# A change to a kernel

A Trainium2 kernel in raw Bass. Each change is traced through the code before it is run; then its result is given, and at the end why.

## The inputs

From the reference program:

~~~python
D_MODEL = 1024
BATCH = 1
SEQ = 1024
DEPTH = 1
N_MEM = 256
ATTN_HEADS = 8
ATTN_KV_HEADS = 2
ATTN_HEAD_DIM = 64
ATTN_WIDTH = ATTN_HEADS * ATTN_HEAD_DIM
ATTN_KV_WIDTH = ATTN_KV_HEADS * ATTN_HEAD_DIM
WINDOW = 128
BLOCK = 128
RET_HEADS = 4
RET_HEAD_DIM = 128
RET_WIDTH = RET_HEADS * RET_HEAD_DIM
RET_CHUNK = 128
MIX_WIDTH = ATTN_WIDTH + RET_WIDTH
IN_COLS = ATTN_WIDTH + 2 * ATTN_KV_WIDTH + 4 * RET_WIDTH
XA_HEADS = 4
XA_HEAD_DIM = D_MODEL // XA_HEADS
D_FF = -(-(8 * D_MODEL) // (3 * 256)) * 256
ROPE_THETA = 10000.0
EPS = 1e-6
kernel_name = "hybrid_swa_retention_memxattn_block"
_drawn_inputs = setup_inputs
def setup_inputs(seed: int = 0) -> dict:
    key = jax.random.key(seed)
    ks = jax.random.split(key, 24)
    f32 = jnp.float32
    def w(k, shape, fan_in):
        return jax.random.normal(k, shape, f32) * (fan_in ** -0.5)
    def gain(k, n):
        return 1.0 + 0.05 * jax.random.normal(k, (DEPTH, n), f32)
    base = 1.0 - jnp.exp2(-5.0 - jnp.arange(RET_HEADS, dtype=f32))
    base_logit = jnp.log(base / (1.0 - base))
    return {
        "x": jax.random.normal(ks[0], (BATCH, SEQ, D_MODEL), f32),
        "mem": jax.random.normal(ks[1], (BATCH, N_MEM, D_MODEL), f32),
        "norm_mix_pre": gain(ks[2], D_MODEL),
        "norm_mix_post": gain(ks[3], D_MODEL),
        "w_in": w(ks[4], (DEPTH, D_MODEL, IN_COLS), D_MODEL),
        "attn_sink": 0.5 * jax.random.normal(ks[5], (DEPTH, ATTN_HEADS), f32),
        "attn_out_norm": gain(ks[6], ATTN_WIDTH),
        "ret_decay_fwd": base_logit[None] + 0.1 * jax.random.normal(ks[7], (DEPTH, RET_HEADS), f32),
        "ret_decay_bwd": base_logit[None] + 0.1 * jax.random.normal(ks[8], (DEPTH, RET_HEADS), f32),
        "ret_gn": gain(ks[9], RET_WIDTH),
        "w_out": w(ks[10], (DEPTH, MIX_WIDTH, D_MODEL), MIX_WIDTH),
        "norm_xa_pre": gain(ks[11], D_MODEL),
        "norm_xa_post": gain(ks[12], D_MODEL),
        "norm_mem": gain(ks[13], D_MODEL),
        "xa_wq": w(ks[14], (DEPTH, D_MODEL, D_MODEL), D_MODEL),
        "xa_wkv": w(ks[15], (DEPTH, D_MODEL, 2 * D_MODEL), D_MODEL),
        "xa_wo": w(ks[16], (DEPTH, D_MODEL, D_MODEL), D_MODEL),
        "norm_ffn_pre": gain(ks[17], D_MODEL),
        "norm_ffn_post": gain(ks[18], D_MODEL),
        "ffn_w_gu": w(ks[19], (DEPTH, D_MODEL, 2 * D_FF), D_MODEL),
        "ffn_w_down": w(ks[20], (DEPTH, D_FF, D_MODEL), D_FF),
    }
def setup_inputs(seed=0):
    import zlib
    import numpy as np
    out = dict(_drawn_inputs(seed))
    spreads = {}
    factors = {'attn_sink': 8.0, 'ret_gn': 2.868}
    for name, (base, spread) in spreads.items():
        noise = np.random.default_rng([zlib.crc32(name.encode()), seed]).standard_normal(out[name].shape)
        drawn = base * np.exp(spread * noise) if base else spread * noise
        out[name] = __import__('jax').numpy.asarray(drawn.astype(out[name].dtype))
    for name, factor in factors.items():
        out[name] = (out[name] * factor).astype(out[name].dtype)
    return out
~~~

## The kernel

This version passes the check below. Parts that the changes do not touch are left out, as marked.

~~~python
from contextlib import ExitStack
import concourse.bass as bass
from concourse import mybir
import numpy as np
F32 = mybir.dt.float32
F32R = mybir.dt.float32r
ALU = mybir.AluOpType
ACT = mybir.ActivationFunctionType
AX = mybir.AxisListType
P = 128
D = 1024
S = 1024
NT = S // P
NK = D // P
# ... lines 15 to 18 left out
RH, RD = 4, 128
# ... lines 20 to 25 left out
C_RK, C_RV, C_RG = C_RQ + RH * RD, C_RQ + 2 * RH * RD, C_RQ + 3 * RH * RD
IN_COLS = C_RG + RH * RD
ZP = 8
ZW = IN_COLS // ZP
# ... lines 30 to 32 left out
RING = 4
NC = DFF // P
NG = NC // 2
U_Z = 0
U_O = U_Z + ZP * NK
U_KV = U_O + 2 * NK
U_Q = U_KV + 4 * NK
U_XO = U_Q + 7 * RING
# ... lines 41 to 74 left out
    return ACT_EV["h2"] + 6 * c + t + 1 + (4 if c >= 2 else 0)
def h2_turned(t):
    return TURNED["h2"] + 2 * t + (4 if t >= 4 else 0)
# ... lines 78 to 85 stand in the diff
    return (min(n + 2, NT) - max(n - 1, 0)) * P
def host_constants():
# ... lines 88 to 96 left out
    decay = np.concatenate([np.maximum(diff, 0), np.maximum(-diff, 0),
                            np.broadcast_to(np.concatenate([i + 1, P - i]), (P, 2 * P))], 1).astype(np.float32)
# ... lines 99 to 106 left out
def build(nc, x, mem, norm_mix_pre, norm_mix_post, w_in, attn_sink, attn_out_norm, ret_decay_fwd,
# ... lines 108 to 110 left out
    with ExitStack() as ctx:
        def sb(name, shape, dt=F32):
            return ctx.enter_context(nc.sbuf_tensor(name, shape, dt))
        def sem(name):
            return ctx.enter_context(nc.semaphore(name))
        def overlay(*layouts):
            made = {}
            for n, layout in enumerate(layouts):
# ... lines 119 to 124 left out
        R = overlay(
            [("raw_a", [P, 4, 512], F32), ("wz", [P, 1, 2, 512], F32R), ("gate", [P, 2, 512], F32),
# ... lines 127 to 136 stand in the diff
        st6 = tables[:, (RH + 3) * P:].rearrange("p (n c) -> p n c", c=6)
        squares = tables[:, 0:D]
        gain_a = sb("gain_a", [P, D])
        gain_b = sb("gain_b", [P, D])
        zero = sb("zero", [P, 1])
# ... lines 142 to 180 left out
               sm[:, :, :, :].rearrange("p a b c -> p (a b c)")[:, NT * 2 * RD:NT * 2 * RD + NT * P].rearrange(
                   "p (n i) -> p n i", n=NT)]
# ... lines 183 to 188 stand in the diff
            [("z_2", [P, NT, IN_COLS], F32), ("junk_d", [P, 1536], F32), ("qtab_1", [P, RH, 2, P], F32),
             ("powers", [P, 4 * P], F32)],
            [("z_4", [P, NT, IN_COLS], F32), ("part", [P, NT, 512], F32)],
# ... lines 192 to 202 left out
            [("tok_t2", [P, 2, 4, 512], F32R), ("ws", [P, 4, 2, 512], F32R), ("tok_t4", [P, 2, 4, 512], F32R),
             ("tok_t3", [P, 2, 4, 512], F32R), ("raw_b", [P, 4, 512], F32), ("ev", [P, 4, 512], F32),
             ("fa", [P, 4, 512], F32), ("fs", [P, 4, 512], F32), ("wa", [P, 2, 2, 512], F32R)],
            [("wd_11", [P, 12, 512], F32), ("yf", [P, NT, D], F32), ("x1_6", [P, 2, D], F32),
             ("right_b", [P, 2, 2, 512], F32R), ("x1_7", [P, 2, D], F32), ("x1_8", [P, 4, D], F32),
             ("left_b", [P, 2, 2, 512], F32R)],
# ... lines 209 to 214 stand in the diff
            Z[n] for n in ("m_hi", "m_lo", "mem_t", "pTx", "px", "qX", "x1", "y", "vM", "kM"))
        tok_t2, ws, tok_t3, fa, fs, raw_b, ev, tok_t4, wa = (
            Z[n] for n in ("tok_t2", "ws", "tok_t3", "fa", "fs", "raw_b", "ev", "tok_t4", "wa"))
        wd_11, yf, x1_6, right_b, x1_7, x1_8, left_b = (
            Z[n] for n in ("wd_11", "yf", "x1_6", "right_b", "x1_7", "x1_8", "left_b"))
        w0 = Z["w0"]
        tq_sum, tq_hi, tq_lo = Z["tq_sum"], Z["tq_hi"], Z["tq_lo"]
        wd_rest = H["wd_rest"]
        w_hi2, w_lo2 = Z["w_hi2"], Z["w_lo2"]
        w_hi3, w_lo3 = Z["w_hi3"], Z["w_lo3"]
        part = Z["part"]
# ... lines 226 to 233 left out
        w_loaded = [sem(f"w_loaded{i}") for i in range(RING)]
        w_first = [sem(f"w_first{i}") for i in range(RING)]
        w_rounded = sem("w_rounded")
# ... lines 237 to 243 stand in the diff
        tile_done = sem("tile_done")
        turned = sem("turned")
        act_ev = sem("act_ev")
# ... lines 247 to 250 left out
        band_in = sem("band_in")
        rope_in = sem("rope_in")
# ... lines 253 to 347 left out
        first_in = sem("first_in")
        y_gain = sem("y_gain")
# ... lines 350 to 355 stand in the diff
        win_v = w_in[0].rearrange("(k p) m -> k p m", p=P)
        wout_v = w_out[0].rearrange("(k p) m -> k p m", p=P)
        wkv_v = xa_wkv[0].rearrange("(k p) m -> k p m", p=P)
        wq_v = xa_wq[0].rearrange("(k p) m -> k p m", p=P)
        wo_v = xa_wo[0].rearrange("(k p) m -> k p m", p=P)
        wgu_v = ffn_w_gu[0].rearrange("(h k p) (two f) -> two h p k f", h=2, p=P, two=2)
# ... lines 362 to 367 stand in the diff
        def rows(v, lo=0, hi=None):
            return v[0:1, :].partition_broadcast(P) if hi is None else v[0:1, lo:hi].partition_broadcast(P)
        def bank(b, n=512):
            return ps[:, b, 0:n]
        def first_raw(k):
            return raw[:, k, 0:ZW] if k < RING else z[:, k - RING, 2 * D:2 * D + ZW]
# ... lines 374 to 382 stand in the diff
            kind, k = PRODUCTS_Q[n // RING], n % RING
            if kind in WEIGHT_SUMS:
                return w_sums[WEIGHT_SUMS.index(kind), k]
            i, j = int(kind[0]) - 1, int(kind[1]) - 1
            return wq_v[RING * j + k, :, i * 512:(i + 1) * 512]
# ... lines 388 to 394 left out
        GATE_LO, GATE_HI, UP_LO, UP_HI = range(4)
        def block_of(b):
            return b // 2, b % 2
        def raw_block(c, b):
            return (raw_a, raw_b)[c % 2][:, b, :]
# ... lines 400 to 472 left out
        def _(sp):
            def load(u, k, dst, src):
                sp.wait_ge(w_split, u + (k - RING + 1))
                sp.dma_start(dst, src).then_inc(w_loaded[k % RING], 16)
            def piece(u, view, cols, width):
                for k in range(NK):
                    load(u, k, raw[:, k % RING, 0:width], view[k, :, cols])
            sp.dma_start(z[:, 0, 0:D], x_v[0]).then_inc(x_in[0], 16)
            sp.dma_start(gain_a[:, :], rows(norm_mix_pre)).then_inc(ga_in, 16)
            for k in range(RING):
                sp.dma_start(first_raw(k), win_v[k, :, 0:ZW]).then_inc(w_loaded[k], 16)
            sp.dma_start(z[:, 1, 0:D], x_v[1]).then_inc(x_in[1], 16)
            for k in range(RING, NK):
# ... lines 486 to 501 stand in the diff
                i = n // RING - 2
# ... lines 503 to 530 stand in the diff
                sp.dma_start(x1[:, t, :], x1_rows[t]).then_inc(x_in[t], 16)
            for q in range(4):
                piece(U_XO + q * NK, wo_v, slice((q % 2) * 512, (q % 2 + 1) * 512), 512)
            def chunk_in(c):
                for b in (GATE_LO, GATE_HI, UP_LO, UP_HI) if c == 0 else (GATE_LO, UP_LO, GATE_HI, UP_HI):
                    if c == 0:
                        sp.wait_ge(w_split, U_F - RING + b + 1)
# ... lines 538 to 548 left out
                    two, half = block_of(b)
                    sp.dma_start(raw_block(c, b).rearrange("p (k f) -> p k f", k=4),
                                 wgu_v[two, half, :, :, c * P:(c + 1) * P]).then_inc(g_in[c % 2][b], 16)
            def rows_out(i, g, src, ready, n):
                sp.wait_ge(ready, n)
                sp.dma_start(f_rows[i, g], src).then_inc(f_saved[i], 16)
# ... lines 555 to 588 left out
            def down_in(name, dst, half, g0, g1, col):
                sp.dma_start(dst, wd_v[half, :, g0:g1, col:col + 512]).then_inc(d_in[name], 16)
# ... lines 591 to 602 left out
            for n, (name, g) in enumerate(pieces):
# ... lines 604 to 631 left out
        def _(pool):
            def split(u, u0, k, width, loads=None, hi=w_hi, lo=w_lo, used=None):
                s = k % RING
                w_used_up = u + (k - RING + 1) if used is None else used
                n = 16 * ((u0 + k) // RING)
                pool.wait_ge(w_loaded[s], n if loads is None else loads * 16 + n)
                pool.wait_ge(w_used, w_used_up)
                nc.gpsimd.tensor_tensor(hi[:, s, 0:width], raw[:, s, 0:width],
                                        zero[:, 0:1].broadcast_to([P, width]), ALU.add).then_inc(w_rounded, 1)
                pool.wait_ge(w_rounded, u + (k + 1 - (4 * NK if u0 >= U_Q else 0) - (RING if u0 > U_O else 0)))
                nc.gpsimd.tensor_tensor(lo[:, s, 0:width], raw[:, s, 0:width], hi[:, s, 0:width].bitcast(F32),
                                        ALU.subtract).then_inc(w_split, 1)
            pool.wait_ge(set_up, 1)
            for k in range(0, NK, 2):
# ... lines 646 to 649 left out
                nc.gpsimd.tensor_tensor(lo, first_raw(k), hi.bitcast(F32), ALU.subtract).then_inc(w_split, 2 if k else 1)
            def weight_sums(r, step):
# ... lines 652 to 658 stand in the diff
                    nc.gpsimd.tensor_tensor(a11, a21, a11, ALU.subtract).then_inc(summed_w, 1)
                elif step == 2:
                    pool.wait_ge(summed_w, done + 2)
# ... lines 662 to 676 stand in the diff
                pool.wait_ge(r_st, 2 * (h + 1))
                for f in range(2):
                    nc.gpsimd.tensor_tensor(qdec[f][:, h, :].rearrange("p (n i) -> p n i", n=NT),
                                            rqT[:, h, :].rearrange("p (n i) -> p n i", n=NT),
                                            qtab[:, h, f, :].unsqueeze(1).broadcast_to([P, NT, P]),
# ... lines 682 to 690 left out
            def low_part(k):
                pool.wait_ge(o_rounded, k - RING + 1)
                nc.gpsimd.tensor_tensor(w_lo[:, k % RING, :], raw[:, k % RING, :], w_hi[:, k % RING, :].bitcast(F32),
                                        ALU.subtract).then_inc(w_split, 1)
# ... lines 695 to 711 left out
                    split(u0 + NK, u0 + NK, k, 512, used=u0 + k + 1)
            output_units(U_O)
# ... lines 714 to 726 stand in the diff
                nc.gpsimd.tensor_tensor(w_lo[:, k, :], raw[:, k, :], w_hi[:, k, :].bitcast(F32),
                                        ALU.subtract).then_inc(w_split, 1)
            def xo_low(n):
                hi, lo = (w_hi2, w_lo2) if 3 * NK <= n < 3 * NK + RING else (w_hi, w_lo)
                pool.wait_ge(xo_rounded, n + 1)
                nc.gpsimd.tensor_tensor(lo[:, n % RING, :], raw[:, n % RING, :], hi[:, n % RING, :].bitcast(F32),
                                        ALU.subtract).then_inc(w_split, 1)
            for n in range(4 * NK):
                xo_low(n)
            def weight_sum_of(c, n):
                a, b, op = {1: (raw_block(c, UP_LO), raw_block(c, UP_HI), ALU.add),
# ... lines 738 to 751 left out
            def weight_low(c, j):
                src = {0: raw_block(c, GATE_LO), 1: raw_block(c, GATE_HI), 2: weight_sum[2], 3: weight_sum[1],
# ... lines 754 to 756 left out
                nc.gpsimd.tensor_tensor(lo, src, hi.bitcast(F32), ALU.subtract).then_inc(g_lo, 1)
# ... lines 758 to 817 left out
        def _(pe):
# ... lines 819 to 824 left out
            def product(u, nbanks, width, bank_free, operands, b0=0, nk=NK, done=tile_done, ready=None, between=lambda: None):
                for k in range(nk):
                    if k == RING:
                        between()
                    if ready is None:
                        pe.wait_ge(w_split, u + (k + 1))
# ... lines 831 to 910 left out
            for i in range(2 * len(groups)):
                src, steps = groups[i // 2]
# ... lines 913 to 1000 left out
            def outputs(h):
                pe.wait_ge(r_qd, 2 * h + 2)
                pe.wait_ge(r_scan, 14 * (h + 1))
                for n in range(NT):
# ... lines 1005 to 1017 left out
                    for i, (a, b) in enumerate(terms):
# ... lines 1019 to 1024 left out
            def half_product(k0, done0):
                for k in range(k0, k0 + 4):
                    pe.wait_ge(w_split, U_O + k + 1)
                    for t in range(NT):
                        if k == k0:
                            pe.wait_ge(dve_ev, done0 + t + 1)
                        last = three(ps[:, t, :], t_hi[:, k, t * P:(t + 1) * P], t_lo[:, k, t * P:(t + 1) * P],
                                     w_hi[:, k % RING, :], w_lo[:, k % RING, :], k == k0, k == k0 + 3)
# ... lines 1033 to 1052 left out
            def turn_mem(t):
# ... lines 1054 to 1056 left out
                turn_rows(m, lambda j: mem_t[:, m, j * P:(j + 1) * P], 2 * m,
                          lambda: pe.wait_ge(scaled, NT + m + 1),
                          lambda half: pe.wait_ge(act_ev, ACT_EV["o"] + 2 * m + half + 1))
            last_piece(U_O + NK, lambda t: pe.wait_ge(part_in, t + 1), w_hi2, w_lo2,
                       last_order=[*range(RING, NK), *range(RING)], behind=turn_mem)
            def turn_tile(stage, n0, t):
                def bank_free(half):
                    if t >= 2:
                        pe.wait_ge(dve_ev, DVE_EV[stage] + 2 * (t - 2) + half + 1)
                    if t in (4, 5):
                        pe.wait_ge(act_ev, kv_seen(1, 1) + 4 + 2 * (t - 4) + half + 1)
# ... lines 1068 to 1070 left out
            def turn_keys():
                pe.wait_ge(act_ev, kv_seen(1, 1))
                pe.wait_ge(dve_ev, DVE_EV["h2"] + 8)
                for i in range(4):
                    for j in range(4):
                        kt, mt = divmod(4 * i + j, NM)
# ... lines 1077 to 1086 stand in the diff
                        between=turn_keys if c == 2 else lambda: None)
                if c == 0:
                    pe.wait_ge(act_ev, ACT_EV["h2"])
                turn_tile("h2", NT + NM, 2 * c)
                turn_tile("h2", NT + NM, 2 * c + 1)
            def query_product(j):
# ... lines 1093 to 1097 left out
                for k in range(RING):
                    pe.wait_ge(w_split, U_Q + RING * j + k + 1)
                    if kind in ("S2", "S3", "22") and k % 2 == 0:
                        pe.wait_ge(tok_low, TOK_LOW + 2 * ("S2", "S3", "22").index(kind) + k // 2 + 1)
                    for m in range(4):
                        if k == 0:
                            if kind == "11":
                                pe.wait_ge(act_ev, kv_seen(2 + m // 2, m % 2))
# ... lines 1106 to 1118 left out
                        last = three(ps[:, b0 + m, :], w_hi[:, k, w], w_lo[:, k, w], high[:, k, :], low[:, k, :],
# ... lines 1120 to 1181 left out
            def quarter(q):
                u = U_XO + q * NK
                for k in range(NK):
                    if q == 2 and k >= RING:
                        turn_rows_h3(k - RING)
                    pe.wait_ge(w_split, u + k + 1)
# ... lines 1188 to 1229 left out
            def turn_sums(ns):
                for n in ns:
# ... lines 1232 to 1239 left out
                    src = sum_rows(n)
# ... lines 1241 to 1335 left out
        def _(act):
            def square_root(i, src, scratch, n, ready):
                ready()
                nc.scalar.activation(scratch, src, ACT.Square, accum_out=ss[:, i:i + 1]).then_inc(summed, 1)
# ... lines 1340 to 1342 left out
            def hi_parts(n, dst, col):
                for half in range(2):
                    act.wait_ge(turned, n + half + 1)
                    b = turn_bank(n + half)
                    nc.scalar.activation(dst[:, 4 * half:4 * half + 4, col:col + P],
                                         bank(b).rearrange("p (k i) -> p k i", k=4), ACT.Copy).then_inc(act_ev, 1)
            def tile_ready(stage, c, t, nbanks, u):
                if t < nbanks - 1:
                    act.wait_ge(tile_done, c * (nbanks - 1) + (TILES[stage] + t + 1))
                else:
                    act.wait_ge(w_used, u + NK)
# ... lines 1354 to 1358 left out
            def first_round(k):
                act.wait_ge((w_loaded if k < RING else w_first)[k % RING], 16)
                nc.scalar.activation(first_split(k)[0], first_raw(k), ACT.Copy).then_inc(w_rounded, 1)
            def first_out(t):
                tile_ready("z", 0, t, NT, U_Z)
                nc.scalar.activation(z[:, t, 0:ZW], bank(t % 4, ZW), ACT.Copy).then_inc(z0_out, 1)
# ... lines 1365 to 1382 left out
            act.dma_start(ropet[:, :], rope_tables).then_inc(rope_in, 16)
            act.dma_start(band[:, :], band_mask).then_inc(band_in, 16)
            act.dma_start(gain_b[:, 0:512], rows(attn_out_norm)).then_inc(gb_in, 16)
# ... lines 1386 to 1392 stand in the diff
            act.wait_ge(roped, ROPE_R)
            act.dma_start(powers[:, :], decay_powers).then_inc(pow_in, 16)
# ... lines 1395 to 1405 left out
            act.wait_ge(pow_in, 16)
            for h in range(RH):
# ... lines 1408 to 1413 stand in the diff
            for i in range(0, 26, 2):
                act.wait_ge(turned, TURNED["qk"] + i + 1)
                nc.scalar.activation(qk_dst(i), bank(i % 8), ACT.Copy).then_inc(act_ev, 1)
            act.wait_ge(act_ev, ACT_EV["qk"])
# ... lines 1418 to 1431 left out
            def copy_probs(s, j):
# ... lines 1433 to 1437 left out
                nc.scalar.activation(pTw[:, j, 0:nk], bank(4 + q % 3, nk), ACT.Copy).then_inc(w_pa, 1)
# ... lines 1439 to 1448 left out
            def decayed_values(h):
                act.wait_ge(r_kv, NT * h) if h else act.wait_ge(w_tr, G * steps)
                for f in range(2):
                    nc.scalar.activation(vdec[:, :, f, :], z[:, :, C_RV + h * RD:C_RV + (h + 1) * RD], ACT.Copy,
                                         scale=vtab[:, f * RH + h:f * RH + h + 1]).then_inc(r_vd, 1)
            def hi_half(t, half):
                n = TURNED["c"] + NT * half + t
                act.wait_ge(turned, n + 1)
                nc.scalar.activation(t_hi[:, 4 * half:4 * half + 4, t * P:(t + 1) * P],
                                     bank(turn_bank(n)).rearrange("p (k i) -> p k i", k=4), ACT.Copy).then_inc(act_ev, 1)
            def round_out(k):
                act.wait_ge(w_loaded[k % RING], 16 * ((U_O + k) // RING))
                act.wait_ge(w_used, U_O + k - RING + 1)
                nc.scalar.activation(w_hi[:, k % RING, :], raw[:, k % RING, :], ACT.Copy).then_inc(o_rounded, 1)
# ... lines 1463 to 1467 left out
            for h in range(RH):
# ... lines 1469 to 1472 left out
                for b in range(2):
                    act.wait_ge(r_y, NT * h + 4 * (b + 1))
                    nc.scalar.activation(z[:, 4 * b:4 * b + 4, C_RQ + h * RD:C_RQ + (h + 1) * RD],
                                         bank(6 + b).rearrange("p (n e) -> p n e", n=4), ACT.Copy).then_inc(r_yc, 1)
# ... lines 1477 to 1483 left out
            for t in range(NT):
# ... lines 1485 to 1488 left out
                nc.scalar.activation(part[:, t, :], bank(t), ACT.Copy).then_inc(part_out, 1)
# ... lines 1490 to 1505 left out
            rounds = 0
            def round_units(n):
                nonlocal rounds
                for _ in range(min(n, 4 * NK - rounds)):
                    u, slot = U_KV + rounds, (U_KV + rounds) % RING
# ... lines 1511 to 1516 stand in the diff
                    i = I_H2 + SEQ_H2.index((kind, t))
                    if kind == "post":
                        act.wait_ge(act_ev, ACT_EV["o"] + t + 1)
# ... lines 1520 to 1522 left out
            def mem_high(m):
                for half in range(2):
                    act.wait_ge(turned, TURNED["mem"] + 2 * m + half + 1)
                    nc.scalar.activation(m_hi[:, 4 * half:4 * half + 4, m * P:(m + 1) * P],
                                         bank(2 * m + half).rearrange("p (k i) -> p k i", k=4), ACT.Copy).then_inc(m_act, 1)
            def upper_out(t):
                tile_ready("o", 1, t, NT, U_O + NK)
                nc.scalar.activation(y[:, t, 512:1024], bank(t), ACT.Copy).then_inc(act_ev, 1)
# ... lines 1531 to 1552 left out
            def q_round(n):
                act.wait_ge(w_loaded[n % RING], 16 * ((U_Q + n) // RING))
                act.wait_ge(w_used, U_Q + n - RING + 1)
                nc.scalar.activation(w_hi[:, n % RING, :], raw[:, n % RING, :], ACT.Copy).then_inc(q_rounded, 1)
            for c in range(4):
                if c == 2:
                    for i in range(4):
                        act.wait_ge(turned, TURNED_K + i + 1)
                        nc.scalar.activation(kM[:, 2 * i:2 * i + 2, :], bank(4 + i).rearrange("p (k m) -> p k m", k=2),
                                             ACT.Copy).then_inc(act_ev, 1)
# ... lines 1563 to 1565 left out
                for t in range(NM):
                    if t == 0:
                        act.wait_ge(tile_done, TILES["kv"] + c + 1)
                    else:
                        act.wait_ge(w_used, U_KV + NK * (c + 1))
                    dst = kst if c < 2 else vM
                    nc.scalar.activation(dst[:, t, (c % 2) * 512:(c % 2 + 1) * 512], bank(2 * (c % 2) + t),
                                         ACT.Copy).then_inc(act_ev, 1)
# ... lines 1574 to 1589 left out
            def q_chunk(j, m):
                if m < 3:
                    act.wait_ge(q_done, Q_DONE + 3 * j + m + 1)
                else:
                    act.wait_ge(w_used, U_Q + RING * (j + 1))
            def q_copy(j, m):
                q_chunk(j, m)
                dst = qX[:, 4 + m, 0:512] if j == 0 else qX[:, m, 0:512]
                nc.scalar.activation(dst, bank(m), ACT.Copy).then_inc(q_copied, 1)
            def tok_round(i, h):
                n = 2 * i + h
                act.wait_ge(tok_summed, TOK_SUMMED + 3 * (n + 1))
                if i:
                    act.wait_ge(w_used, U_Q + RING * i)
                nc.scalar.activation(tok_sum_of(i, h)[0][0], tq_sum[:, 2 * h:2 * h + 2, :], ACT.Copy).then_inc(tok_high, 1)
# ... lines 1605 to 1628 left out
            def xo_round(n):
                act.wait_ge(w_loaded[n % RING], 16 * ((U_XO + n) // RING))
# ... lines 1631 to 1707 left out
            def weight_high(c, j):
                if j in (0, 1, 6):
                    b = {0: GATE_LO, 1: GATE_HI, 6: UP_HI}[j]
                    act.wait_ge(g_in[c % 2][b], 16 * (c // 2 + 1))
                    src = raw_block(c, b)
                else:
                    n = {2: 2, 3: 1, 4: 3, 5: 4}[j]
                    act.wait_ge(g_sum, c_sums(c, n))
                    src = weight_sum[n]
# ... lines 1717 to 1789 left out
            def bank_copy(c, n):
                dst, src_bank, step, free = {1: (ev[:, 0, :], 0, 1, 1), 2: (ev[:, 1, :], 0, 3, 3), 4: (ev[:, 2, :], 1, 4, 2)}[n]
# ... lines 1792 to 1862 left out
            def down_copy(i):
                for t in range(4):
                    down_done(i, t)
                    dst = {0: yf[:, t, 0:512], 2: yf[:, t, 512:1024], 3: yf[:, 4 + t, 512:1024]}[i]
# ... lines 1867 to 1906 left out
        def _(dve):
# ... lines 1908 to 2058 left out
            def decay_scores(h):
                for b in range(2):
# ... lines 2061 to 2063 left out
                    nc.vector.tensor_tensor(smt[h % 2][:, 4 * b:4 * b + 4, :], bank(b).rearrange("p (n i) -> p n i", n=4),
                                            dtab[:, h, :].unsqueeze(1).broadcast_to([P, 4, P]), ALU.mult).then_inc(r_sm, 1)
            def recurrences(h):
                k = 14 * h
                for i in range(NT - 1):
                    for f, n in ((0, i), (1, NT - 1 - i)):
                        dst = states[:, h % 2, n + 1 if f == 0 else n - 1, f, :]
                        prod = ps[:, 2 + n // 2, (n % 2) * 256 + f * RD:(n % 2) * 256 + (f + 1) * RD]
                        dve.wait_ge(r_kv, NT * h + n // 2 * 2 + 2)
                        if i == 0:
                            nc.vector.tensor_copy(dst, prod).then_inc(r_scan, 1)
                        else:
                            dve.wait_ge(r_scan, k - 1)
                            nc.vector.scalar_tensor_tensor(out=dst, in0=states[:, h % 2, n, f, :],
                                                           scalar=cdec[:, f * RH + h:f * RH + h + 1], in1=prod,
                                                           op0=ALU.mult, op1=ALU.add).then_inc(r_scan, 1)
# ... lines 2080 to 2090 left out
            def lo_half(t, half):
                n = NT * half + t
                dve.wait_ge(act_ev, ACT_EV["c"] + n + 1)
# ... lines 2094 to 2120 left out
            for t in range(NT):
# ... lines 2122 to 2125 left out
                nc.vector.tensor_tensor(y[:, t, 0:512], bank(t), part[:, t, :], ALU.add).then_inc(part_in, 1)
# ... lines 2127 to 2132 left out
            def post_rows(t):
# ... lines 2134 to 2139 left out
                nc.vector.tensor_tensor(x1[:, t, :], x1[:, t, :], y[:, t, :], ALU.add).then_inc(added, 1)
# ... lines 2141 to 2152 left out
            def mem_low(m):
                for half in range(2):
                    dve.wait_ge(m_act, 2 * m + half + 1)
                    nc.vector.tensor_tensor(m_lo[:, 4 * half:4 * half + 4, m * P:(m + 1) * P],
                                            bank(2 * m + half).rearrange("p (k i) -> p k i", k=4),
                                            m_hi[:, 4 * half:4 * half + 4, m * P:(m + 1) * P].bitcast(F32),
                                            ALU.subtract).then_inc(dve_ev, 1)
# ... lines 2160 to 2165 left out
            pre_rows(1)
            post_rows(3)
# ... lines 2168 to 2203 stand in the diff
                _, a, b = tok_sum_of(i, h)
                dst, n = tq_sum[:, 2 * h:2 * h + 2, :], TOK_SUMMED + 3 * (2 * i + h)
# ... lines 2206 to 2210 left out
                nc.vector.tensor_tensor(dst, a[0].bitcast(F32), b[0].bitcast(F32), ALU.subtract).then_inc(tok_summed, 1)
                dve.wait_ge(tok_summed, n + 1)
                nc.vector.tensor_tensor(dst, dst, a[1].bitcast(F32), ALU.add).then_inc(tok_summed, 1)
                dve.wait_ge(tok_summed, n + 2)
                nc.vector.tensor_tensor(dst, dst, b[1].bitcast(F32), ALU.subtract).then_inc(tok_summed, 1)
# ... lines 2216 to 2219 left out
            def q_chunk(j, m):
                if m < 3:
                    dve.wait_ge(q_done, Q_DONE + 3 * j + m + 1)
                else:
                    dve.wait_ge(w_used, U_Q + RING * (j + 1))
            def q_join(n, j, b0, dst, other):
                for m in range(4):
# ... lines 2227 to 2231 left out
                    nc.vector.tensor_tensor(dst(m), bank(b0 + m), other(m), ALU.add).then_inc(q_joined, 1)
# ... lines 2233 to 2299 left out
            def first_half(t):
                dve.wait_ge(xo_sq, t + 1)
                nc.vector.tensor_scalar(first_ms(t), first_ss(t), 1.0 / D, EPS, ALU.mult, ALU.add).then_inc(xo_ms, 1)
                nc.vector.tensor_tensor(y[:, t, 0:512], bank(t % 4), gain_a[:, 0:512], ALU.mult).then_inc(xo_gain, 1)
            def residual_rows(t):
# ... lines 2305 to 2311 left out
                nc.vector.scalar_tensor_tensor(out=x1[:, t, :], in0=y[:, t, :], scalar=rstd[:, i:i + 1], in1=x1[:, t, :],
                                               op0=ALU.mult, op1=ALU.add).then_inc(added, 1)
# ... lines 2314 to 2535 left out
        args.append(nc.dram_tensor(name, a.shape, _mybir.dt.from_np(a.dtype), kind="ExternalInput").ap())
# ... lines 2537 to 2542 left out
~~~

## The check

Each version is built for the chip and then run in the instruction-level simulator with its race detector on. The run must end, and the outputs must be finite and agree with the reference within bounds. A version can fail by a data race, a semaphore race, a deadlock, NaN or inf, wrong values, a read of memory that it has not written, or a refusal by the build. The simulator fills memory that was never written with NaN and refuses most reads of bytes that still belong to an earlier tile. The race detector takes semaphore waits and drains, with what follows from them, as order. Queue order serves between TensorE's matmuls and transposes, except in the row-tile case below; on another engine it does not order a compute instruction's write after an earlier compute instruction's read, whatever the distance. It also counts as data races, when nothing orders them, two engines on one PSUM bank and 32-partition quadrant, reads included; two matmuls from different row tiles of one tiling mode into one bank and quadrant; and two Pool instructions in which different Q7 cores both read or both write the same 16 partitions, the cores being counted from each operand's start partition. A wait on an engine's compute instruction covers its earlier compute instructions. Most reads of SBUF or PSUM bytes last written under another tensor's name are refused, padding included.

## Change 1, to the kernel above

~~~diff
--- before.py
+++ after.py
@@ -78,8 +78,17 @@
 PRODUCTS_Q = ("11", "12", "S1", "S4", "S2", "S3", "22")
 WEIGHT_SUMS = ("S1", "S2", "S3", "S4")
 SUM_ROUNDS = RING
-def kv_on_dve(n):
-    return n % RING == 2
+ROUNDS = SUM_ROUNDS + NK
+def stage_of(r):
+    return 0 if r == ROUNDS - 1 else r % 2
+def tiles_of(r):
+    return 4 if r < SUM_ROUNDS else 2
+def staged(r):
+    return sum(tiles_of(i) for i in range(r + 1) if stage_of(i) == stage_of(r))
+def stage_turn(r):
+    return max([i for i in range(r) if stage_of(i) == stage_of(r)], default=None)
+def lo_ahead(n):
+    return n % 2 == 1
 def H2_HI(t):
     return ACT_EV["h2"] + 6 * (t // 2) + 2 + 2 * (t % 2) + (4 if t >= 4 else 0)
 def width(n):
@@ -127,10 +136,12 @@
              ("t_sum", [P, 4, 512], F32)],
             [("right_a", [P, 2, 2, 512], F32R), ("scratch", [P, D], F32), ("free_3", [P, D], F32),
              ("left_a", [P, 2, 2, 512], F32R)],
+            [("raw_k", [P, RING, 512], F32), ("hi_k", [P, RING, 512], F32), ("lo_k", [P, RING, 512], F32)],
             [("raw", [P, RING, 512], F32), ("w_hi", [P, RING, 512], F32R), ("w_lo", [P, RING, 512], F32R)],
         )
         raw, w_hi, w_lo, raw_a, wz, gate, t_sum, right_a, scratch, left_a = (
             R[n] for n in ("raw", "w_hi", "w_lo", "raw_a", "wz", "gate", "t_sum", "right_a", "scratch", "left_a"))
+        lo_k = R["lo_k"]
         tables = sb("tables", [P, RH * P + 3 * P + RH * NT * 6])
         dtab = tables[:, 0:RH * P].rearrange("p (h i) -> p h i", h=RH)
         band = tables[:, RH * P:(RH + 3) * P]
@@ -183,6 +194,7 @@
         Z = overlay(
             [("z", [P, NT, IN_COLS], F32), ("ropet", [P, 2 * NT * (AD // 2 + RD // 2)], F32),
              ("rope_a", [P, D], F32), ("rope_b", [P, D], F32)],
+            [("z_r", [P, NT, IN_COLS], F32R)],
             [("z_3", [P, NT, IN_COLS], F32), ("w_hi3", [P, RING, 512], F32R), ("w_lo3", [P, RING, 512], F32R)],
             [("z_1", [P, NT, IN_COLS], F32), ("junk_c", [P, 1536], F32), ("qtab", [P, RH, 2, P], F32),
              ("pTw", [P, G, 3 * P], F32)],
@@ -209,6 +221,7 @@
             [("x1", [P, NT, D], F32), ("y", [P, NT, D], F32), ("vM", [P, NM, D], F32), ("kM", [P, NK, N_MEM], F32),
              ("free_1", [P, 4096], F32), ("free_2", [P, 2 * D], F32)],
         )
+        z_r = Z["z_r"]
         z, ropet, rope_a, rope_b, junk_c, qtab, pTw, powers = (
             Z[n] for n in ("z", "ropet", "rope_a", "rope_b", "junk_c", "qtab", "pTw", "powers"))
         m_hi, m_lo, mem_t, pTx, px, qX, x1, y, vM, kM = (
@@ -237,7 +250,6 @@
         o_rounded = sem("o_rounded")
         mem_rounded = sem("mem_rounded")
         w_split = sem("w_split")
-        kv_low = sem("kv_low")
         first_odd = sem("first_odd")
         w_used = sem("w_used")
         z0_out = sem("z0_out")
@@ -350,6 +362,7 @@
         out_ready = sem("out_ready")
         sums_in, sums_out, summed_w = [w_first[0], w_first[2]], [w_first[1], w_first[3]], first_odd
         SUMS_IN, SUMS_OUT, SUMMED_W = 16, 16, 3
+        kv_lo_in, KV_LO_IN = [rope_in, band_in], 16
         q_rounded, q_done, q_copied, q_joined, Q_ROUNDED, Q_DONE, Q_COPIED, Q_JOINED = dk_a, r_st, r_yc, r_vd, 14, 8, 8, 8
         tok_summed, tok_high, tok_low, TOK_SUMMED, TOK_HIGH, TOK_LOW = r_scan, r_sm, r_qd, 60, 8, 8
         x1_out, X1_OUT = pow_in, 16
@@ -362,6 +375,7 @@
         wd_v = ffn_w_down[0].rearrange("(g two p) m -> two p g m", two=2, p=P)
         f_rows = nc.dram_tensor("f_rows", [PROD, NG, P, 512], F32).ap()
         x1_rows = nc.dram_tensor("x1_rows", [NT, P, D], F32).ap()
+        kv_lo = nc.dram_tensor("kv_lo", [2 * NK, P, 512], F32).ap()
         w_sums = nc.dram_tensor("w_sums", [len(WEIGHT_SUMS), RING, P, 512], F32).ap()
         x_v = x[0].rearrange("(t p) d -> t p d", p=P)
         out_v = out[0].rearrange("(t p) d -> t p d", p=P)
@@ -374,9 +388,12 @@
         def first_split(k):
             hi, lo = (w_hi3, w_lo3) if k < RING else (w_hi, w_lo)
             return hi[:, k % RING, 0:ZW], lo[:, k % RING, 0:ZW]
-        def sum_stage(r, b):
-            c = (ZP - 1) * ZW if r % 2 == 0 else (ZP - 2) * ZW
-            return z[:, 2 * b:2 * b + 2, c:c + 256]
+        def sum_stage(r, b, of=None):
+            c = (ZP - 1 - stage_of(r)) * ZW
+            return (z if of is None else of)[:, 2 * b:2 * b + 2, c:c + 256]
+        def kv_unit(r, b):
+            n = 4 * (r - SUM_ROUNDS) + 2 * b + 1
+            return wkv_v[n % NK, :, n // NK * 512:(n // NK + 1) * 512]
         def two(ap):
             return ap.rearrange("p (t f) -> p t f", t=2)
         def q_weights(n):
@@ -486,16 +503,22 @@
                 sp.dma_start(first_raw(k), win_v[k, :, 0:ZW]).then_inc(w_first[k % RING], 16)
             for t in range(2, NT):
                 sp.dma_start(z[:, t, 0:D], x_v[t]).then_inc(x_in[t], 16)
-            def sums_load(r):
-                if r >= 2:
-                    sp.wait_ge(sums_out[r % 2], SUMS_OUT + 64 * (r // 2))
-                for b, (j, i) in enumerate(((0, 0), (1, 0), (0, 1), (1, 1))):
-                    sp.dma_start(sum_stage(r, b), two(wq_v[RING * j + r % RING, :, i * 512:(i + 1) * 512])).then_inc(
-                        sums_in[r % 2], 16)
-            def sums_store(r):
+            def stage_load(r):
+                before = stage_turn(r)
+                if before is not None:
+                    sp.wait_ge(sums_out[stage_of(r)], SUMS_OUT + 16 * staged(before))
+                for b in range(tiles_of(r)):
+                    j, i = b % 2, b // 2
+                    src = wq_v[RING * j + r, :, i * 512:(i + 1) * 512] if r < SUM_ROUNDS else kv_unit(r, b)
+                    sp.dma_start(sum_stage(r, b), two(src)).then_inc(sums_in[stage_of(r)], 16)
+            def stage_store(r):
                 sp.wait_ge(summed_w, SUMMED_W + 4 * (r + 1))
-                for b, n in enumerate((1, 3, 0, 2)):
-                    sp.dma_start(two(w_sums[n, r % RING]), sum_stage(r, b)).then_inc(sums_out[r % 2], 16)
+                for b in range(tiles_of(r)):
+                    if r < SUM_ROUNDS:
+                        sp.dma_start(two(w_sums[(1, 3, 0, 2)[b], r]), sum_stage(r, b)).then_inc(sums_out[stage_of(r)], 16)
+                    else:
+                        sp.dma_start(two(kv_lo[2 * (r - SUM_ROUNDS) + b]), sum_stage(r, b)).then_inc(
+                            sums_out[stage_of(r)], 16)
             for n in range(NK, ZP * NK):
                 c, k = divmod(n, NK)
                 load(c * NK + U_Z, k, raw[:, k % RING, 0:ZW], win_v[k, :, c * ZW:(c + 1) * ZW])
@@ -503,28 +526,36 @@
                 if n % RING == RING - 1:
                     if n == NK + RING - 1:
                         sp.wait_ge(w_split, NK)
-                    if 2 <= i < SUM_ROUNDS + 2:
-                        sums_store(i - 2)
-                    if i < SUM_ROUNDS:
-                        sums_load(i)
+                    if 2 <= i < ROUNDS + 1:
+                        stage_store(i - 2)
+                    if i < ROUNDS - 1 or i == ROUNDS:
+                        stage_load(min(i, ROUNDS - 1))
+            stage_store(ROUNDS - 1)
             with sp.Fori(0, 2) as c:
                 piece(c * NK + U_O, wout_v, bass.ts(c, 512), 512)
+            def raw_free(n):
+                if lo_ahead(n):
+                    sp.wait_ge(mem_rounded, n + 1)
+                else:
+                    sp.wait_ge(w_split, U_KV + n + 2)
             for n in range(4 * NK):
                 c, k = divmod(n, NK)
                 dst, src = raw[:, k % RING, :], wkv_v[k, :, c * 512:(c + 1) * 512]
-                if n >= RING and kv_on_dve(n - RING):
-                    sp.wait_ge(kv_low, n // RING)
+                if n < RING:
+                    load(U_KV, k, dst, src)
+                else:
+                    raw_free(n - RING)
                     sp.dma_start(dst, src).then_inc(w_loaded[k % RING], 16)
-                else:
-                    load(U_KV + c * NK, k, dst, src)
                 if 2 * NK <= n < 3 * NK:
                     t = n - 2 * NK
                     sp.wait_ge(added, t + 1)
                     sp.dma_start(x1_rows[t], x1[:, t, :]).then_inc(x1_out, 16)
-            for i in range(2):
-                sp.wait_ge(sums_out[i], SUMS_OUT + 64 * SUM_ROUNDS // 2)
             for n in range(7 * RING):
-                load(U_Q, n, raw[:, n % RING, :], q_weights(n))
+                if n < RING:
+                    raw_free(4 * NK - RING + n)
+                    sp.dma_start(raw[:, n, :], q_weights(n)).then_inc(w_loaded[n], 16)
+                else:
+                    load(U_Q, n, raw[:, n % RING, :], q_weights(n))
             sp.wait_ge(w_used, U_Q + 5 * RING)
             sp.wait_ge(tok_low, TOK_LOW + 6)
             for t in range(NT):
@@ -652,7 +683,7 @@
                 a11, a12, a21, a22 = (sum_stage(r, b) for b in range(4))
                 done = SUMMED_W + 4 * r
                 if step == 0:
-                    pool.wait_ge(sums_in[r % 2], SUMS_IN + 64 * (r // 2 + 1))
+                    pool.wait_ge(sums_in[stage_of(r)], SUMS_IN + 16 * staged(r))
                     nc.gpsimd.tensor_tensor(a21, a21, a22, ALU.add).then_inc(summed_w, 1)
                 elif step == 1:
                     pool.wait_ge(summed_w, done + 1)
@@ -662,15 +693,26 @@
                     nc.gpsimd.tensor_tensor(a12, a12, a11, ALU.subtract).then_inc(summed_w, 1)
                 else:
                     nc.gpsimd.tensor_tensor(a22, a22, a11, ALU.subtract).then_inc(summed_w, 1)
+            def low_ahead(r, step):
+                b = step % 2
+                raw_b, hi_b, lo_b = sum_stage(r, b), sum_stage(r, 2 + b, z_r), sum_stage(r, b, z_r)
+                if step < 2:
+                    pool.wait_ge(sums_in[stage_of(r)], SUMS_IN + 16 * staged(r))
+                    nc.gpsimd.tensor_tensor(hi_b, raw_b, zero[:, 0:1].unsqueeze(2).broadcast_to([P, 2, 256]),
+                                            ALU.add).then_inc(summed_w, 1)
+                else:
+                    pool.wait_ge(summed_w, SUMMED_W + 4 * r + b + 1)
+                    nc.gpsimd.tensor_tensor(lo_b, raw_b, hi_b.bitcast(F32), ALU.subtract).then_inc(summed_w, 1)
             for n in range(NK, ZP * NK):
                 c, k = divmod(n, NK)
                 if c == 1:
                     split(NK + U_Z, U_Z, k, ZW, loads=2, used=k + 1 if k < RING else None)
                 else:
                     split(c * NK + U_Z, U_Z, k, ZW, loads=c * 2)
-                r = n // RING - 3
-                if 0 <= r < SUM_ROUNDS:
-                    weight_sums(r, n % RING)
+                i = n // RING - 3
+                if 0 <= i < ROUNDS - 1 or i == ROUNDS:
+                    r = min(i, ROUNDS - 1)
+                    (weight_sums if r < SUM_ROUNDS else low_ahead)(r, n % RING)
             pool.wait_ge(dk_v, 12)
             pool.wait_ge(sc_ready, NT * AH)
             for h in range(RH):
@@ -714,13 +756,10 @@
             def mem_low(n):
                 k = n % RING
                 pool.wait_ge(mem_rounded, n + 1)
-                if n and kv_on_dve(n - 1):
-                    pool.wait_ge(kv_low, n // RING + 1)
                 nc.gpsimd.tensor_tensor(w_lo[:, k, :], raw[:, k, :], w_hi[:, k, :].bitcast(F32),
-                                        ALU.subtract).then_inc(w_split, 2 if n and kv_on_dve(n - 1) else 1)
-            for n in range(4 * NK):
-                if not kv_on_dve(n):
-                    mem_low(n)
+                                        ALU.subtract).then_inc(w_split, 2)
+            for n in range(0, 4 * NK, 2):
+                mem_low(n)
             for n in range(7 * RING):
                 k = n % RING
                 pool.wait_ge(q_rounded, Q_ROUNDED + n + 1)
@@ -1077,10 +1116,11 @@
                         last = transpose_to(4 + i, j * P, kst[:, mt, kt * P:(kt + 1) * P])
                     last.then_inc(turned, 1)
             def kv_ready(n):
-                if kv_on_dve(n):
-                    pe.wait_ge(kv_low, n // RING + 1)
+                if lo_ahead(n):
+                    pe.wait_ge(mem_rounded, n + 1)
+                    pe.wait_ge(kv_lo_in[n % RING // 2], KV_LO_IN + 16 * (n // RING + 1))
                 else:
-                    pe.wait_ge(w_split, U_KV + n + 1)
+                    pe.wait_ge(w_split, U_KV + n + 2)
             for c in range(4):
                 product(c * NK + U_KV, NM, 512, lambda t: pe.wait_ge(act_ev, kv_seen(c - 2, t)) if c >= 2 else None,
                         rows_by_weights(m_hi, m_lo, 512), b0=2 * (c % 2), ready=lambda k: kv_ready(c * NK + k),
@@ -1386,7 +1426,12 @@
             act.dma_start(gain_b[:, 512:1024], rows(ret_gn)).then_inc(gb_in, 16)
             act.wait_ge(scaled, NT)
             act.dma_start(gain_a[:, :], rows(norm_mix_post)).then_inc(ga_in, 16)
-            with act.Fori(1, ZP - 1) as c:
+            with act.Fori(1, ZP - 2) as c:
+                for t in range(NT):
+                    tile_ready("z", c, t, NT, c * NK + U_Z)
+                    nc.scalar.activation(z[:, t, bass.ds(c * ZW, ZW)], bank(t, ZW), ACT.Copy).then_inc(act_ev, 1)
+            act.wait_ge(sums_out[1], SUMS_OUT + 16 * staged(ROUNDS - 3))
+            for c in (ZP - 2,):
                 for t in range(NT):
                     tile_ready("z", c, t, NT, c * NK + U_Z)
                     nc.scalar.activation(z[:, t, bass.ds(c * ZW, ZW)], bank(t, ZW), ACT.Copy).then_inc(act_ev, 1)
@@ -1408,6 +1453,7 @@
                 for f in range(2):
                     nc.scalar.activation(qtab[:, h, f, :], powers[:, (2 + f) * P:(3 + f) * P], ACT.Exp,
                                          scale=lg[:, f * RH + h:f * RH + h + 1]).then_inc(dk_a, 1)
+            act.wait_ge(sums_out[0], SUMS_OUT + 16 * staged(ROUNDS - 1))
             for t in range(NT):
                 tile_ready("z", ZP - 1, t, NT, (ZP - 1) * NK + U_Z)
                 nc.scalar.activation(z[:, t, (ZP - 1) * ZW:ZP * ZW], bank(t, ZW), ACT.Copy).then_inc(act_ev, 1)
@@ -1511,6 +1557,8 @@
                     act.wait_ge(w_loaded[slot], 16 * (u // RING))
                     act.wait_ge(w_used, u - RING + 1 if rounds >= RING else u - NK + 1)
                     nc.scalar.activation(w_hi[:, slot, :], raw[:, slot, :], ACT.Copy).then_inc(mem_rounded, 1)
+                    if lo_ahead(rounds):
+                        act.dma_start(lo_k[:, slot, :], kv_lo[rounds // 2]).then_inc(kv_lo_in[slot // 2], 16)
                     rounds += 1
             def sums(*steps):
                 for kind, t in steps:
@@ -2168,36 +2216,23 @@
             mem_low(0)
             pre_rows(2)
             mem_low(1)
-            def kv_unit_low(n):
-                k = n % RING
-                dve.wait_ge(mem_rounded, n + 1)
-                nc.vector.tensor_tensor(w_lo[:, k, :], raw[:, k, :], w_hi[:, k, :].bitcast(F32),
-                                        ALU.subtract).then_inc(kv_low, 1)
             def row_lows(t):
                 lo_parts(H2_HI(t), h2_turned(t), t_hi, t_lo, t * P)
             post_rows(4)
             post_rows(5)
             pre_rows(3)
-            kv_unit_low(2)
             post_rows(6)
-            kv_unit_low(6)
             post_rows(7)
-            kv_unit_low(10)
             row_lows(0)
             row_lows(1)
             pre_rows(4)
-            kv_unit_low(14)
             pre_rows(5)
-            kv_unit_low(18)
             row_lows(2)
             row_lows(3)
             pre_rows(6)
-            kv_unit_low(22)
             pre_rows(7)
-            kv_unit_low(26)
             row_lows(4)
             row_lows(5)
-            kv_unit_low(30)
             row_lows(6)
             row_lows(7)
             def tok_sum(i, h):
~~~

### Trace

1. Inventory.
- Constants: `kv_on_dve` gives way to `ROUNDS` = 12, `stage_of`, `tiles_of`, `staged`, `stage_turn`, `lo_ahead`.
- Overlay R gains `raw_k`, `hi_k`, `lo_k` (F32). Overlay Z gains `z_r` (F32R).
- `kv_low` is removed. `kv_lo_in` reuses `rope_in` and `band_in` from 16. DRAM `kv_lo` is [16, P, 512].
- `sum_stage` takes a tensor and uses `stage_of`; `kv_unit` is new.
- SP: `stage_load`, `stage_store`, `raw_free`, and a changed start of the Q loads.
- Pool: `low_ahead` is added, and `mem_low` runs on even units with increment 2.
- PE: `kv_ready` changes.
- ACT: z column pieces 6 and 7 wait on `sums_out`, and odd KV rounds issue a DMA into `lo_k`.
- DVE: `kv_unit_low` and its calls are removed.

2. Do the stage columns fit? IN_COLS is 512 + 256 + 2048 = 2816, so ZW = 352. Stage 0 is columns 2464..2720 and stage 1 is 2112..2368, both inside the row. `first_raw(k)` for k ≥ 4 covers 2048..2400 in rows 0..3, which meets stage 1. The first load into a stage comes at n = 11, after `sp.wait_ge(w_split, NK)`. The overlap is ordered.

3. Do SP and Pool rounds agree? SP has i = n//4 - 2. At n = 11, i = 0 and round 0 loads. At i = 2, store(0) then load(2) run. At i = 10, store(8) and load(10). At i = 11 (n = 55) there is only store(9). At i = 12 (n = 59), store(10) and load(11). The last store(11) follows the loop. Pool has i = n//4 - 3: round 0 at n = 12..15, round 10 at n = 52..55, nothing at 56..59, round 11 at 60..63. Each round adds 4 to `summed_w`, so `SUMMED_W + 4 * (r + 1)` matches, including 3 + 48 for round 11.

4. Stage counts. Stage 1 holds rounds 1, 3, 5, 7, 9, with 4 + 4 + 2 + 2 + 2 = 14 tiles. ACT waits for 16 + 224 before piece 6. Stage 0 holds 0, 2, 4, 6, 8, 10, 11, with 18 tiles, and ACT waits for 16 + 288 before piece 7. For round 11, `stage_turn` returns 10, so the load waits for the stores of round 10. Full totals are awaited, so two transfers sharing a semaphore do no harm.

5. Could the new ACT waits close a cycle? Store(9) needs Pool round 9, done by n = 51, and SP reaches it at n = 55. PE's piece 6 needs banks of piece 5, which ACT emptied before waiting. PE can therefore release ring slots through 55. Store(11) needs n = 60..63, and piece 6 is copied out before ACT's later wait. No cycle appears.

6. Order inside `low_ahead`. For round 4, steps 0 and 1 read tiles 0 and 1 and write high parts to tiles 2 and 3. Steps 2 and 3 wait for `SUMMED_W + 4r + b + 1` and then put low parts over tiles 0 and 1. Tiles 2 and 3 were last read by store(2), which load(4) awaited, and Pool waits for load(4). At round 6, load(6) has awaited store(4), which awaited all four Pool steps. The bytes are ordered. Operands are SBUF only, legal for GpSimd.

7. Under which names are those bytes touched? Pool's write is through `sum_stage(r, b, z_r)`, the tensor `z_r` of its own layout. The store is `sp.dma_start(two(kv_lo[...]), sum_stage(r, b))` with `of=None`, so it reads `z`. Between Pool's step 2 of round 4 and store(4), nothing writes these bytes under `z`; the piece written there by ACT is held behind `sums_out`. So the first kv store, at i = 6 (n = 35), reads bytes last written under `z_r`. The check refuses precisely such a read. The body of `overlay` is left out, but its entries carry separate names, shapes and dtypes, and fillers such as `free_3` and `z_2` look like real allocations laid side by side. If they were views of one tensor, the refusal would not arise; that part is unseen.

8. Is the high part affected too? `hi_b.bitcast(F32)` reads `z_r`, which wrote it. That access is consistent. The raw tile reads `z`, written by DMA as `z`; from round 6 on, the DMA restores the name on tiles 0 and 1 before the read. Only the store crosses.

9. Unit mapping. Round 4 loads units 1 and 3 into `kv_lo[0]` and `kv_lo[1]`; round 7 loads 13 and 15 into 6 and 7; round 11 loads 29 and 31 into 14 and 15. ACT reads `kv_lo[rounds // 2]`: unit 1 takes 0, unit 31 takes 15. The values agree. DRAM order: ACT has awaited both complete `sums_out` totals before any KV round.

10. The second crossing. ACT does `act.dma_start(lo_k[:, slot, :], ...)` and PE's product reads low weights, per `mem_low` in `w_lo`, for odd units. `lo_k` and `w_lo` hold the same offsets since `raw_k` and `hi_k` match `raw` and `w_hi` in size. No instruction rewrites an odd slot under `w_lo` before PE: `for n in range(0, 4 * NK, 2)` covers even units only. So the same refusal stands here, later. The Trainium skill's DMA page says a float32r destination counts as a cast and needs GpSimd, so the F32 name keeps the ACT queue legal; it does not make the names equal.

11. Semaphores of the KV part. Unit 1 needs `kv_lo_in[0]` ≥ 32, unit 3 needs `kv_lo_in[1]` ≥ 32, unit 5 needs `kv_lo_in[0]` ≥ 48, unit 31 needs 16 + 128. Each slot pair has one DMA per four units, and ACT's `w_used` wait before the next DMA implies PE had consumed the former. Even unit 0: Pool adds 2, PE waits `U_KV + 2`. Unit 30: PE waits `U_KV + 32`, the total. `w_split` keeps its old final value for Q.

12. Raw reuse. Before unit 5 overwrites slot 1, SP waits `mem_rounded` ≥ 2, and ACT is then the only reader of odd raw. For unit 4, SP waits `w_split` ≥ `U_KV + 2`. The first four Q loads use units 28..31 in the same way. DVE's removed reads leave no `kv_low` wait in the printed code.

13. Weighing. Order, counts and values hold. The certain fault under the stated naming rule is the SP store of `z` over `z_r` bytes in round 4, met before `w_lo` over `lo_k`. The reservation is the unprinted overlay body and how it names its tensors. The forecast is a refused read of bytes belonging to another tensor.

Verdict before the run: it reads memory that it has not written, or goes out of bounds (chance of passing: 30 in 100).

### Result

The version read memory that it had not written, or went out of bounds.

~~~text
RuntimeError: Attempt to read data for sbuf tensor z (id: 58) accessed memory that's potentially conflicting with
  - z_r (line 131, 
~~~

## Trying a fix

Step 7 found it: `z` (id 58) is the store's source, and `z_r` (line 131; the message is cut there) the last writer. The store must name `z_r`. Step 10's slip, `lo_k` against likely `w_lo` reads, is mended at its DMA, the printed side.

~~~diff
--- before.py
+++ after.py
@@ -518,5 +518,5 @@
                         sp.dma_start(two(w_sums[(1, 3, 0, 2)[b], r]), sum_stage(r, b)).then_inc(sums_out[stage_of(r)], 16)
                     else:
-                        sp.dma_start(two(kv_lo[2 * (r - SUM_ROUNDS) + b]), sum_stage(r, b)).then_inc(
+                        sp.dma_start(two(kv_lo[2 * (r - SUM_ROUNDS) + b]), sum_stage(r, b, z_r).bitcast(F32)).then_inc(
                             sums_out[stage_of(r)], 16)
             for n in range(NK, ZP * NK):
@@ -1559,5 +1559,5 @@
                     nc.scalar.activation(w_hi[:, slot, :], raw[:, slot, :], ACT.Copy).then_inc(mem_rounded, 1)
                     if lo_ahead(rounds):
-                        act.dma_start(lo_k[:, slot, :], kv_lo[rounds // 2]).then_inc(kv_lo_in[slot // 2], 16)
+                        act.dma_start(w_lo[:, slot, :].bitcast(F32), kv_lo[rounds // 2]).then_inc(kv_lo_in[slot // 2], 16)
                     rounds += 1
             def sums(*steps):
~~~

Both transfers now use the name of the other side of the handover, and the `bitcast(F32)` views keep both ends F32, so neither DMA casts. Waits, byte ranges and space totals are unchanged. The main risk is the build: it may refuse an F32 DMA as producer of a float32r matmul operand once it writes `w_lo` itself. A lesser risk is a fault beyond round 4 that the refused read hid. Passing looks more likely than not. Chance of passing: 66 in 100.

The patched version passed the check.

The run confirms the two renamed transfers together, but not the second alone: PE's default low operand is in left-out lines, so that hunk rests on a guess marked "likely". The build's feared refusal did not come. The patch quiets the naming check: bytes, waits and order are as before, with no order added and no part of the change given up (not run on a chip). `raw_k`, `hi_k` and `lo_k` remain as names that no printed instruction reads or writes.

## Why change 1 failed

The deciding rule is the stated check, which refuses a read of bytes last written under another tensor's name. Before the change no such crossing stood here: the sums were loaded, computed and stored through `z` alone, and the KV low parts were written straight to `w_lo`. By the code only the checker objects: the store waits for all four Pool steps of its round, and both names cover the same columns.

The trace in hindsight. Steps 6 and 7 decided it and hold: the store's bytes are ordered, but they cross from one name to another. Recounted: n = 35 for store(4), 14 and 18 tiles, waits of 240 and 304, `kv_lo` indices 0, 7 and 15, and `kv_lo_in` targets 32, 48 and 144 agree with the code. The failing run settles step 7's doubt about the unprinted `overlay` body: the checker treats `z` and `z_r` as separate tensors. Step 10's refusal was never reached, and its reading of `w_lo` by PE rests on left-out lines; in the patched version that crossing is gone. Step 5 rested partly on PE bank waits that are left out, though the patched version keeps those ACT waits and ends.

To carry over. When a change writes bytes through another overlaid name, follow every later reader of those bytes, DMA stores included, and check that each one uses the name of the last writer.
